# A change to a kernel

A Trainium2 kernel in raw Bass. Each change is traced through the code before it is run; then its result is given, and at the end why.

## The inputs

From the reference program:

~~~python
D_MODEL = 1024
BATCH = 1
SEQ = 512
DEPTH = 2
RET_WIDTH = D_MODEL // 2
RET_HEAD_DIM = 64
RET_HEADS = RET_WIDTH // RET_HEAD_DIM
DIFF_WIDTH = D_MODEL - RET_WIDTH
DIFF_HEAD_DIM = 64
DIFF_V_DIM = 2 * DIFF_HEAD_DIM
DIFF_HEADS = DIFF_WIDTH // DIFF_V_DIM
MIX_WIDTH = RET_WIDTH + DIFF_WIDTH
D_IN_PROJ = 4 * RET_WIDTH + 3 * DIFF_WIDTH
D_FF = -(-8 * D_MODEL // (3 * 256)) * 256
CHUNK = 128
Q_BLOCK = 128
EPS = 1e-6
CTX_LEN = 256
GRID_W = 64
N_MIXERS = 3
HEAD_DIM = 64
N_HEADS = D_MODEL // HEAD_DIM
N_KV_HEADS = max(1, N_HEADS // 4)
NA_WIN_H = 8
NA_WIN_W = 16
NA_QCOLS = 16
NA_KCOLS = NA_QCOLS + NA_WIN_W
SWA_RADIUS = 128
ROPE_THETA = 10000.0
D_FF_2 = ((8 * D_MODEL // 3 + 127) // 128) * 128
CONV_W = 3
RMS_EPS = 1e-6
NEG_INF = -1e30
N_LAYERS_NA = (DEPTH + N_MIXERS - 1) // N_MIXERS
N_LAYERS_SWA = (DEPTH + N_MIXERS - 2) // N_MIXERS
N_LAYERS_GA = (DEPTH + N_MIXERS - 3) // N_MIXERS
_drawn_inputs = setup_inputs
def setup_inputs(seed=0):
    out = dict(first_inputs(seed))
    for name, value in second_inputs(seed + 1).items():
        if name != "x":
            out[name + "_2"] = value
    return out
def setup_inputs(seed=0):
    import zlib
    import numpy as np
    out = dict(_drawn_inputs(seed))
    spreads = {}
    factors = {'ret_norm_g': 4.442,
     'dq_norm_g': 4.166,
     'dk_norm_g': 4.032,
     'lambda_q1': 2.861,
     'diff_norm_g': 3.921,
     'ffn_norm_g': 2.939,
     'ctx_2': 3.268,
     'b_mod_2': 3.475,
     'g_attn_2': 8.0,
     'g_ffn_2': 8.0,
     'na_g_q_2': 8.0,
     'na_g_k_2': 8.0,
     'na_rpb_2': 8.0,
     'swa_g_q_2': 8.0,
     'swa_g_k_2': 21.518,
     'swa_sink_2': 8.0,
     'ffn_conv_b_2': 8.0}
    for name, (base, spread) in spreads.items():
        noise = np.random.default_rng([zlib.crc32(name.encode()), seed]).standard_normal(out[name].shape)
        drawn = base * np.exp(spread * noise) if base else spread * noise
        out[name] = jnp.asarray(drawn.astype(out[name].dtype))
    for name, factor in factors.items():
        out[name] = (out[name] * factor).astype(out[name].dtype)
    return out
~~~

## The kernel

This version passes the check below. Parts that the changes do not touch are left out, as marked.

~~~python
from contextlib import ExitStack
import concourse.bass as bass
from concourse import mybir
import numpy as np
P = 128
D = 1024
KT = D // P
S = 512
C = 256
T2 = S + C
DEPTH = 2
HD = 64
D_FF = 2816
FT = D_FF // P
FH = FT // 2
GRID = 64
ROWS = S // GRID
# ... lines 18 to 21 left out
CTX_AT = S + 2
# ... lines 23 to 29 left out
def _small(name, width):
    SMALL[name] = (sum(w for _, w in SMALL.values()), width)
for _name, _width in (
    ("g_attn", DEPTH * KT), ("g_ffn", DEPTH * KT), ("g_ret", DEPTH), ("g_diff", DEPTH),
    ("g_dqk", DEPTH * 8), ("g_na", 16), ("g_swa", 10), ("decay", DEPTH * 16), ("slope", 4),
    ("sink", 16), ("conv", DEPTH * 2 * FT * 4), ("g2_attn", DEPTH * KT * 2), ("g2_ffn", DEPTH * KT * 2),
    ("b_mod", DEPTH * 48 * 2),
# ... lines 37 to 47 stand in the diff
def lo_part(ph, k):
    tiles = POOL_TILES[ph["kind"]]
# ... lines 50 to 55 stand in the diff
        kw.update(kind=kind, **{k + "0": v for k, v in count.items()})
        phases.append(kw)
    def split_h():
        count["h"] += 1
        count["h_pool"] += len(POOL_TILES[phases[-1]["kind"]])
        count["h_dve"] += KT - len(POOL_TILES[phases[-1]["kind"]])
    def norm(block, layer, which, T):
        add("norm", block=block, layer=layer, which=which, T=T)
        count["norm"] += 1
        split_h()
    def proj(weight, first, units, T, tile0, func="copy"):
        add("proj", weight=weight, first=first, units=units, T=T, tile0=tile0, func=func, K=KT)
        count["unit"] += units
    def normed(weight, first, units, T, tile0, gains):
        add("normed", weight=weight, first=first, units=units, T=T, tile0=tile0, gains=gains, K=KT)
        count["unit"] += units
        count["hn"] += units
    def resid(weight, first, T, gate, K):
        add("resid", weight=weight, first=first, units=KT, T=T, gate=gate, K=K)
        count["unit"] += KT
    def hidden(kind, weight, first, T, layer, half):
        add(kind, weight=weight, first=first, units=2 * FH, T=T, layer=layer, half=half, K=KT)
        count["unit"] += 2 * FH
        count[kind] += FH
    for l in range(DEPTH):
        norm(1, l, "attn", S)
# ... lines 82 to 117 left out
    for ph, after in zip(phases, phases[1:]):
# ... lines 119 to 123 left out
    for n, ph in enumerate(phases):
# ... lines 125 to 133 left out
def segments(T, at=S):
    segs = [(0, 0, S, 0)]
    if T == T2:
        segs.append((S, at, C, 1))
    return segs
def _f_y(n):
    return 2 * (n + 1) if n < 4 else 8 + (n - 3)
def build(nc, d, out):
    phases = schedule()
    total_units = phases[-1]["unit0"]
    with ExitStack() as stack:
        def sem(name):
            return stack.enter_context(nc.semaphore(name))
        top = [nc.sbuf_base]
        names = [0]
        def at(offset, shape, dt=F32, name="t"):
# ... lines 150 to 156 left out
        def sb(name, shape, dt=F32):
            t = at(top[0], shape, dt, name)
            top[0] += nbytes(shape)
            return t
# ... lines 161 to 170 left out
        xT = sb("xT", [P, KT, T2])
        h_at = top[0]
        h_hi = sb("h_hi", [P, KT, T2], F32R)
        h_lo = sb("h_lo", [P, KT, T2], F32R)
        h_size = top[0] - h_at
        w_raw = [sb(f"w_raw{i}", [P, UNIT]) for i in range(2)]
# ... lines 177 to 183 stand in the diff
        zero1 = sb("zero1", [P, 1])
        eps1 = sb("eps1", [P, 1])
# ... lines 186 to 191 stand in the diff
        top[0] += wide_size
        temp_at = top[0]
        temp_size = 4 * nbytes([P, 4 + ACTW])
        top[0] += temp_size
        assert top[0] <= nc.sbuf_usable_end, (top[0], nc.sbuf_usable_end)
        wide = Area(wide_at, wide_size)
        proj = wide("proj", [P, 24, T2])
        proj1 = at(wide_at, [P, 28, S], F32, "proj1")
        wide = Area(wide_at, wide_size)
        a_hi = wide("a_hi", [P, FH, ACTW], F32R)
        a_lo = wide("a_lo", [P, FH, ACTW], F32R)
        wide = Area(wide_at, wide_size)
# ... lines 204 to 210 stand in the diff
        wide = Area(wide_at + nbytes([P, 28, S]), wide_size - nbytes([P, 28, S]))
        mod_w = wide("mod_w", [P, D])
        mod_junk = wide("mod_junk", [P, D])
        silu_c = wide("silu_c", [P, 2, D])
        temp = Area(temp_at, temp_size)
        u_pad = [temp(f"u_pad{i}", [P, 4 + ACTW]) for i in range(2)]
        conv_y = [temp(f"conv_y{i}", [P, ACTW]) for i in range(2)]
        temp = Area(temp_at, temp_size)
        n_sq = [temp(f"n_sq{i}", [P, T2]) for i in range(2)]
# ... lines 220 to 226 stand in the diff
        f_r = [temp(f"f_r{i}", [P, S]) for i in range(2)]
        temp = Area(temp_at, temp_size)
        r_dpos, r_dneg = temp("r_dpos", [P, STRIP]), temp("r_dneg", [P, STRIP])
        temp = Area(temp_at, temp_size)
        glu_g = temp("glu_g", [P, S])
        glu_a = temp("glu_a", [P, S])
# ... lines 233 to 258 left out
        wide = Area(wide_at + nbytes([P, 12, T2]), wide_size - nbytes([P, 12, T2]))
        s_cos, s_sin = wide("s_cos", [P, S]), wide("s_sin", [P, S])
        s_t1, s_t2 = ([wide(f"s_t{n}{i}", [P, S]) for i in range(2)] for n in (1, 2))
        ps = stack.enter_context(nc.psum_tensor("ps", [P, 8 * 512], F32))
        acc = [ps[:, 1024 * i:1024 * i + 1024] for i in range(2)]
# ... lines 264 to 269 stand in the diff
        w_hi_ready = sem("w_hi_ready")
        w_lo_ready = sem("w_lo_ready")
        mm_done = sem("mm_done")
        acc_free = sem("acc_free")
        mod_loaded, mod_step, mod_kept = sem("mod_loaded"), sem("mod_step"), sem("mod_kept")
# ... lines 275 to 287 stand in the diff
        f_sq_ready, f_sum, f_std, f_recip = sem("f_sq_ready"), sem("f_sum"), sem("f_std"), sem("f_recip")
        f_y_ready = sem("f_y_ready")
        tab = {k: sem("tab_" + k) for k in ("retention", "diff", "na", "swa", "rope")}
        sems = {}
        for k, stage in (("r", "retention"), ("d", "diff")):
            sems[k] = {n: sem(f"{stage}_{n}") for n in (
                "staged_act", "staged_dve", "v_turned", "v_kept", "scored", "biased", "negmax",
                "exped", "recip", "probs", "turned", "kept", "summed", "evacuated", "bias", "mask_arg")}
        n_scored, n_biased, n_exped, n_recip2 = sem("n_scored"), sem("n_biased"), sem("n_exped"), sem("n_recip2")
        n_probs, n_turned, n_kept, n_values = sem("n_probs"), sem("n_turned"), sem("n_kept"), sem("n_values")
        n_taken, n_table, n_zeroed = sem("n_taken"), sem("n_table"), sem("n_zeroed")
        n_v_turned, n_v_kept = sem("n_v_turned"), sem("n_v_kept")
        s_scored, s_biased, s_exped, s_recip = sem("s_scored"), sem("s_biased"), sem("s_exped"), sem("s_recip")
        s_probs, s_turned, s_kept, s_values = sem("s_probs"), sem("s_turned"), sem("s_kept"), sem("s_values")
        s_taken, s_v_turned, s_v_kept, s_sunk = sem("s_taken"), sem("s_v_turned"), sem("s_v_kept"), sem("s_sunk")
        rope_mm, rope_a, rope_b, rope_out = sem("rope_mm"), sem("rope_a"), sem("rope_b"), sem("rope_out")
        rpb_loaded, ctx_in = sem("rpb_loaded"), sem("ctx_in")
        stored = sem("stored")
        block = stack.enter_context(nc.Block())
        def begin(eng, names, others=()):
# ... lines 308 to 316 left out
        def wait_lo(eng, ph, k):
            by_pool, count = lo_part(ph, k)
            eng.wait_ge(h_pool if by_pool else h_dve, count)
        def pairs(eng, ph, body, peel=False):
            begin_, end = ph.get("pairs", (0, ph["units"] // 2))
            if begin_ == 0 and (ph["unit0"] == 0 or peel):
                body(0, ph["unit0"] == 0)
                begin_ = 1
            if end - begin_ == 1:
                body(begin_, False)
            elif end > begin_:
                with eng.Fori(begin_, end) as i:
                    body(i, False)
# ... lines 330 to 335 left out
        def mat(i):
            return mats[:, i, :]
        N_INPUTS = 16 * 2
        @block.sync
        def _(sp):
            sp.wait_ge(x_in[2], 16)
            def weights(ph):
                u0 = ph["unit0"]
                def body(i, first):
# ... lines 345 to 388 left out
        def _(pool):
            def split(ph):
                u0, cols = ph["unit0"], ph["K"] * P
                def body(i, first):
# ... lines 393 to 412 left out
            def rope(ph):
                pool.wait_ge(tab["rope"], 32)
                for n in range(ROPE_TILES):
# ... lines 416 to 418 left out
                    pool.tensor_tensor(s_t2[n % 2][:], proj[:, n, 0:S], s_cos[:], ALU.mult).then_inc(rope_b, 1)
            def lo_tiles(ph, source, T):
                for k in POOL_TILES[ph["kind"]]:
                    pool.wait_ge(h_hi_ready, 8 * ph["h0"] + k + 1)
                    pool.tensor_tensor(h_lo[:, k, 0:T], source(k), h_hi[:, k, 0:T].bitcast(F32), ALU.subtract
                                       ).then_inc(h_pool, 1)
# ... lines 425 to 430 left out
                    lo_tiles(ph, lambda k: n_xn[k % 4][:, 0:ph["T"]], ph["T"])
# ... lines 432 to 434 left out
                    lo_tiles(ph, lambda k: proj[:, k, 0:ph["T"]], ph["T"])
# ... lines 436 to 438 left out
        def _(pe):
            def tile_ready(ph, k):
                if ph["K"] == FH:
                    pe.wait_ge(a_lo_ready, BEGUN + ph["glu0"] + ph["conv0"] - FH + k + 1)
                elif ph["fresh"]:
                    wait_lo(pe, ph["fresh"], k)
            def unit(ph, i, par, first, beside=None):
                u0, K = ph["unit0"], ph["K"]
                hidden = ph["K"] == FH
                hi, lo = (h_hi, h_lo) if not hidden else (b_hi, b_lo) if u0 < MOD_UNITS else (a_hi, a_lo)
                segs = segments(ph["T"], CTX_AT if hidden else S)
                pe.wait_ge(w_lo_ready, i * 2 + (u0 + par + 1))
                if not first:
                    pe.wait_ge(acc_free, i * 2 + (u0 + par - 1))
                for k in range(K):
                    if isinstance(i, int) and i + par == 0:
                        tile_ready(ph, k)
                    for w, r, begin, end in ((w_hi, hi, k == 0, False), (w_hi, lo, False, False),
                                             (w_lo, hi, False, k == K - 1)):
                        for to, frm, n, _ in segs:
                            last = pe.matmul(acc[par][:, to:to + n], w[par][:, k * P:k * P + P],
                                             r[:, k, frm:frm + n], start=begin, stop=end)
                    if k == K - 1:
                        last.then_inc(mm_done, 1)
                    if beside is not None:
                        beside(K * par + k)
            def rotate(ph, n):
                pe.wait_ge(hn_out, ph["hn0"] - ROPE_TILES + n + 1)
                if n >= 2:
                    pe.wait_ge(rope_a, n - 1)
                else:
# ... lines 470 to 519 stand in the diff
                pe.wait_ge(acc_free, ph["unit0"])
                with pe.Fori(0, 4) as j:
                    pe.wait_ge(q["staged_act"], j * 1 + (5 * l + 1))
                    pe.wait_ge(q["staged_dve"], j * 2 + (10 * l + 2))
                    def turn_v():
                        for t in range(4):
                            last = pe.transpose(bank(0)[:, t * P:t * P + P], r_v[:, t * P:t * P + P], mat(IDENT))
# ... lines 527 to 625 left out
            def na(ph):
# ... lines 627 to 643 left out
                def turn_v(j, part):
# ... lines 645 to 648 left out
                    for t in range(4 * part, min(4 * part + 4, 9)):
                        frm = 8 * ROWS * t if t < 7 else S + (t - 7) * P
# ... lines 651 to 661 left out
                def values(s):
# ... lines 663 to 670 left out
                    to, tiles = (bank(2)[:, b * P:b * P + P], [KEY_COL[b] // 8, KEY_COL[b] // 8 + 2, 7, 8]) if b < 4 else \
# ... lines 672 to 692 left out
            def swa(ph):
# ... lines 694 to 720 left out
                def turn(s):
# ... lines 722 to 726 left out
                    for hd in range(2):
                        for c in range(5 if 0 < s % 4 < 3 else 4):
                            at_ = (5 * hd + c) * P
# ... lines 730 to 777 left out
        def _(act):
            begin(act, ("kept",))
            for q in range(4):
                act.dma_start(xT[:, 2 * q:2 * q + 2, 0:S], d["x"][:, 2 * q:2 * q + 2, :]).then_inc(x_in[q], 16)
                if q == 0:
                    act.dma_start(mats[:], d["mats"]).then_inc(constants_in, 16)
# ... lines 784 to 786 left out
            def row(ap):
                return ap.rearrange("p (a n) -> p a n", a=1)
            def hi_part(par, loads, K):
                act.wait_ge(w_loaded[par], loads)
                act.activation(w_hi[par][:, 0:K * P], w_raw[par][:, 0:K * P], ACT.Copy).then_inc(w_hi_ready, 1)
# ... lines 792 to 798 left out
            def units_of(ph, body, peel=0):
# ... lines 800 to 802 left out
                def pair(i, K):
                    def split(par):
                        if K is not None:
                            hi_part(par, i * 16 + (8 * u0 + 32), K)
                    body(i, split)
# ... lines 808 to 815 left out
            def resid(ph):
                T, n0 = ph["norm_T"], ph["norm0"]
                if T == T2:
                    act.wait_ge(ctx_in, 16)
                def body(i, split):
                    for par in range(2):
                        act.wait_ge(mm_done, i * 2 + (ph["unit0"] + par + 1))
                        split(par)
                        if T is not None:
                            act.wait_ge(acc_free, i * 2 + (ph["unit0"] + par + 1))
                            if not (isinstance(i, int) and i == 0):
                                act.wait_ge(n_added, i * 2 + (KT * (n0 - 1) + par))
                            act.activation(row(n_sq[par][:, 0:T]), xT[:, bass.ds(i * 2 + par, 1), 0:T],
                                           ACT.Square).then_inc(n_sq_ready, 1)
                units_of(ph, body, peel=0 if T is None else 1)
            def norm(ph):
                n0, T = ph["norm0"], ph["T"]
                if n0 == 0:
# ... lines 834 to 840 stand in the diff
                else:
# ... lines 842 to 849 stand in the diff
                        act.activation(h_hi[:, k, 0:T], n_xn[k % 4][:, 0:T], ACT.Copy).then_inc(h_hi_ready, 1)
                        continue
                    for to, _, w, c in segments(T):
                        shift = mod[:, ph["layer"], 0 if ph["which"] == "attn" else 3, k, c:c + 1]
                        last = act.activation(h_hi[:, k, to:to + w], n_xn[k % 4][:, to:to + w], ACT.Identity,
                                              bias=shift)
                    last.then_inc(h_hi_ready, 1)
            def take_out(ph):
                def body(i, split):
                    for par in range(2):
                        act.wait_ge(mm_done, i * 2 + (ph["unit0"] + par + 1))
                        dst = proj1 if ph["T"] == S and ph["weight"] == "w_in" else proj
                        if ph["weight"] == "na_qkv":
                            act.activation(by_columns(proj[:, bass.ds(i * 2 + (ph["tile0"] + par), 1), 0:S]),
                                           from_rows(acc[par][:, 0:S]), ACT.Copy)
                            act.activation(proj[:, bass.ds(i * 2 + (ph["tile0"] + par), 1), S:T2],
                                           row(acc[par][:, S:T2]), ACT.Copy).then_inc(acc_free, 1)
                            split(par)
                            continue
                        act.activation(dst[:, bass.ds(i * 2 + (ph["tile0"] + par), 1), 0:ph["T"]],
                                       row(acc[par][:, 0:ph["T"]]),
                                       ACT.Silu if ph["func"] == "silu" else ACT.Copy).then_inc(acc_free, 1)
                        split(par)
                units_of(ph, body)
            def head_norm(ph):
                T, h0 = ph["T"], ph["hn0"]
                dst = proj1 if ph["weight"] == "w_in" else proj
                def square(i, par):
                    act.wait_ge(acc_free, i * 2 + (ph["unit0"] + par + 1))
# ... lines 879 to 890 stand in the diff
                        split(par)
                        square(i, par)
                        if par:
                            root(i, 0)
                        elif not (isinstance(i, int) and i == 0):
                            root(i - 1, 1)
                units_of(ph, body, peel=1 if h0 else 2)
                root(ph["units"] // 2 - 1, 1)
            def glu(ph):
                act.wait_ge(acc_free, ph["unit0"])
                def body(f, split):
# ... lines 902 to 907 left out
                    act.activation(b_hi[:, dyn(f), :], row(glu_a[:]), ACT.Copy).then_inc(glu_hi, 1)
                units_of(ph, body)
            def conv(ph):
                n0, T = ph["conv0"], ph["T"]
                W = ACTW if T == T2 else S
                act.wait_ge(acc_free, ph["unit0"])
                def body(f, split):
                    for par in range(2):
                        act.wait_ge(mm_done, f * 2 + (ph["unit0"] + par + 1))
                        split(par)
                        act.wait_ge(conv_step, BEGUN + f * 7 + 7 * n0)
# ... lines 919 to 921 left out
                    act.wait_ge(conv_step, BEGUN + f * 7 + (7 * n0 + 6))
                    act.activation(conv_y[1][:, 0:W], conv_y[1][:, 0:W], ACT.Silu).then_inc(conv_gate, 1)
                    act.wait_ge(conv_step, BEGUN + f * 7 + (7 * n0 + 7))
                    act.activation(a_hi[:, dyn(f), 0:W], row(conv_y[0][:, 0:W]), ACT.Copy).then_inc(conv_hi, 1)
                units_of(ph, body)
            def retention(ph):
                q, l = sems["r"], ph["layer"]
                def stage(j, scored):
                    act.wait_ge(q["scored"], scored)
                    act.activation(row(r_q[:]), proj1[:, bass.ds(j + 8, 1), :], ACT.Copy).then_inc(q["staged_act"], 1)
                def mask(j, hd):
                    act.wait_ge(q["mask_arg"], BEGUN + j * 4 + (20 * l + 2 * hd + 2))
                    act.activation(r_mask[hd][:], r_mask[hd][:], ACT.Exp).then_inc(q["bias"], 1)
# ... lines 935 to 937 left out
                with act.Fori(0, 4) as j:
                    act.wait_ge(q["v_turned"], BEGUN + j + (4 * l + 1))
                    act.wait_ge(q["summed"], BEGUN + j * 8 + 32 * l)
                    act.activation(r_vs[:].rearrange("p t n -> p (t n)"), bank(0), ACT.Copy).then_inc(q["v_kept"], 1)
# ... lines 942 to 998 left out
            def fin1(ph):
# ... lines 1000 to 1002 left out
                def square(n):
# ... lines 1004 to 1028 left out
            def na(ph):
# ... lines 1030 to 1036 left out
                def exp(s):
                    w = S if s % 6 < 4 else C
                    for hd in range(2):
                        act.wait_ge(n_biased, 2 * s + hd + 1)
                        act.activation(n_s[s % 3][:, hd, 0:w], n_s[s % 3][:, hd, 0:w], ACT.Exp,
                                       bias=stats[:, 6 * (s % 3) + hd:6 * (s % 3) + hd + 1], scale=-1.0,
# ... lines 1043 to 1061 left out
            def swa(ph):
# ... lines 1063 to 1070 left out
                def exp(s):
                    w, at_ = width(s) + 1, 6 * (s % 3)
                    for hd in range(2):
                        act.wait_ge(s_biased, 2 * s + hd + 1)
                        act.activation(s_s[s % 3][:, hd, 0:w], s_s[s % 3][:, hd, 0:w], ACT.Exp,
                                       bias=stats[:, at_ + hd:at_ + hd + 1], scale=-1.0,
# ... lines 1077 to 1130 left out
        def _(dve):
            def row(ap):
                return ap.rearrange("p (a n) -> p a n", a=1)
# ... lines 1134 to 1138 left out
            def setup():
                dve.wait_ge(loaded, N_INPUTS)
                for l in range(DEPTH):
                    for m in range(2):
# ... lines 1143 to 1145 left out
                        dve.tensor_tensor_reduce(lam_prod[:], lam_vec[:, 4 * l + 2 * m, :], lam_vec[:, 4 * l + 2 * m + 1, :],
                                                 1.0, 0.0, ALU.mult, ALU.add, lam[:, n:n + 1]).then_inc(lam_step, 1)
# ... lines 1148 to 1157 left out
                dve.tensor_scalar(col("g_na", 0, 8), col("g_na", 0, 8), HD ** -0.5, None, ALU.mult).then_inc(lam_step, 1)
                dve.tensor_scalar(col("g_swa", 0, 8), col("g_swa", 0, 8), HD ** -0.5, None, ALU.mult).then_inc(lam_step, 1)
                dve.tensor_scalar(lgam[:], lgam[:], -1.0, None, ALU.mult).then_inc(lam_step, 1)
                dve.wait_ge(lam_step, 13)
            def modulation(i, u0):
                first = isinstance(i, int) and i == 0 and u0 == 0
# ... lines 1164 to 1180 left out
            def modulation_end():
# ... lines 1182 to 1186 left out
                for l in range(DEPTH):
                    for w, name in enumerate(("g2_attn", "g2_ffn")):
                        dve.scalar_tensor_tensor(
                            out=gs[:, l, w].rearrange("p k c -> p (k c)"),
                            in0=mod[:, l, 1 + 3 * w].rearrange("p k c -> p (k c)"), scalar=1.0,
                            in1=col(name, 16 * l, 16), op0=ALU.add, op1=ALU.mult).then_inc(mod_ready, 1)
                dve.wait_ge(mod_ready, 5)
            def norm(ph):
                n0, T, g = ph["norm0"], ph["T"], ph["h0"]
                w_i = 0 if ph["which"] == "attn" else 1
# ... lines 1197 to 1204 stand in the diff
                    if k >= 4:
                        wait_lo(dve, ph, k - 4)
# ... lines 1207 to 1215 stand in the diff
                        for to, _, w, c in segments(T):
                            last = dve.tensor_scalar(n_xn[k % 4][:, to:to + w], n_xn[k % 4][:, to:to + w],
                                                     shift(k, c), None, ALU.add)
                    last.then_inc(n_xn_ready, 1)
                def lo(k):
                    dve.wait_ge(h_hi_ready, KT * g + k + 1)
                    for to, _, w, c in segments(T):
# ... lines 1223 to 1226 left out
                    last.then_inc(h_dve, 1)
# ... lines 1228 to 1236 left out
            def head_norm(ph):
                T, h0 = ph["T"], ph["hn0"]
                dst = proj1 if ph["weight"] == "w_in" else proj
                def tile(i, par):
                    return dst[:, bass.ds(i * 2 + (ph["tile0"] + par), 1), 0:T]
                def take(i, par):
                    dve.wait_ge(mm_done, i * 2 + (ph["unit0"] + par + 1))
                    if ph["weight"] == "na_qkv":
                        dve.tensor_copy(by_columns(dst[:, bass.ds(i * 2 + (ph["tile0"] + par), 1), 0:S]),
                                        from_rows(acc[par][:, 0:S]))
                        dve.tensor_copy(dst[:, bass.ds(i * 2 + (ph["tile0"] + par), 1), S:T2],
# ... lines 1248 to 1276 stand in the diff
                    dve.wait_ge(ctx_in, 16)
                if T is not None:
                    dve.wait_ge(a_lo_ready, BEGUN + ph["glu0"] + ph["conv0"])
                    dve.memset(n_sum_sq[:, 0:T], 0.0).then_inc(n_added, 1)
                def body(i, first):
                    if ph["unit0"] < MOD_UNITS:
                        modulation(i, ph["unit0"])
                    for par in range(2):
# ... lines 1285 to 1296 left out
                        if T is not None and not (isinstance(i, int) and i + par == 0):
                            before = KT * (n0 - 1) + par
                            dve.wait_ge(n_sq_ready, i * 2 + (KT * n0 + par))
                            dve.wait_ge(n_added, i * 2 + before)
                            dve.tensor_tensor(n_sum_sq[:, 0:T], n_sum_sq[:, 0:T], n_sq[1 - par][:, 0:T], ALU.add
                                              ).then_inc(n_added, 1)
                pairs(dve, ph, body, T is not None)
            def glu(ph):
                n0 = ph["glu0"]
                with dve.Fori(0, FH) as f:
# ... lines 1307 to 1309 left out
                    dve.wait_ge(a_lo_ready, BEGUN + f + n0)
                    dve.tensor_tensor(glu_a[:], acc[1][:, 0:S], glu_g[:], ALU.mult).then_inc(acc_free, 1)
                    dve.wait_ge(glu_hi, f + (n0 + 1))
                    dve.tensor_tensor(b_lo[:, bass.ds(f, 1), :], row(glu_a[:]),
                                      b_hi[:, bass.ds(f, 1), :].bitcast(F32), ALU.subtract).then_inc(a_lo_ready, 1)
            def conv(ph):
                n0, T, l = ph["conv0"], ph["T"], ph["layer"]
# ... lines 1317 to 1392 left out
            def diff(ph):
# ... lines 1394 to 1397 left out
                def bias(j, b):
# ... lines 1399 to 1494 left out
                    dve.tensor_tensor(h_lo[:, n, 0:ph["T"]], proj[:, n, 0:ph["T"]],
                                      h_hi[:, n, 0:ph["T"]].bitcast(F32), ALU.subtract).then_inc(h_dve, 1)
            def na(ph):
# ... lines 1498 to 1501 left out
                def bias(s):
# ... lines 1503 to 1510 left out
                    for hd in range(2):
                        table = n_bias[:, hd, MASK_KIND[b], :] if b < 4 else n_bias[:, 0, 0, 2 * P:4 * P]
                        at_ = 6 * (s % 3) + hd
                        dve.tensor_tensor_reduce(n_s[s % 3][:, hd, 0:w], bank(4 + 2 * (s % 2) + hd, w), table, -1.0, -NEG,
                                                 ALU.add, ALU.min, stats[:, at_:at_ + 1]).then_inc(n_biased, 1)
                def probs(s):
                    w, at_ = S if s % 6 < 4 else C, 6 * (s % 3)
# ... lines 1518 to 1551 left out
            def swa(ph):
# ... lines 1553 to 1557 left out
                def bias(s):
                    tile, b = divmod(s, 4)
                    w, frm = width(s), (P, 0, 0, 5 * P)[b]
# ... lines 1561 to 1566 left out
                    for hd in range(2):
                        at_ = 6 * (s % 3) + hd
# ... lines 1569 to 1571 left out
                def probs(s):
                    w, at_ = width(s), 6 * (s % 3)
# ... lines 1574 to 1576 left out
                    for hd in range(2):
                        dve.tensor_scalar(s_s[s % 3][:, hd, 0:w], s_s[s % 3][:, hd, 0:w], stats[:, at_ + 4 + hd:at_ + 5 + hd],
                                          None, ALU.mult).then_inc(s_probs, 1)
                def take_out(tile):
                    dve.wait_ge(s_values, 8 * tile + 8)
                    dve.tensor_copy(proj[:, tile, 0:S], bank(3)).then_inc(s_taken, 1)
# ... lines 1583 to 1624 left out
                    swa(ph)
                elif kind == "fin2":
                    fin2(ph)
def constants():
    p = np.arange(P)[:, None]
# ... lines 1630 to 1636 stand in the diff
    mats[:, MEAN1024] = 1 / D
    rot = np.zeros((P, P), np.float32)
    for h in range(2):
        for i in range(HD // 2):
# ... lines 1641 to 1646 stand in the diff
        c = 16 * b + qc
        first = np.clip(c - 8, 0, GRID - 16)
        key = KEY_COL[b] + np.arange(32).reshape(4, 8)
        ok = (key[None] >= first[:, None, None]) & (key[None] < first[:, None, None] + 16)
        mask[:, kind] = np.where(ok, 0.0, NEG)[:, :, None, :]
    k = np.arange(P)[None, :]
    before = np.where(k >= p, 0.0, NEG)
    after = np.where(k <= p, 0.0, NEG)
# ... lines 1655 to 1664 left out
def lay_out(i):
    def units(w):
        L, K, N = w.shape
# ... lines 1668 to 1705 left out
    conv = np.concatenate([i["ffn_conv_w_2"], i["ffn_conv_b_2"][:, None]], 1)
    conv = conv.reshape(DEPTH, 4, 2, FT, P).transpose(4, 0, 3, 2, 1)
    two = lambda v: np.repeat(cols(v), 2, 1)
# ... lines 1709 to 1722 left out
    for n, (_, width) in SMALL.items():
# ... lines 1724 to 1740 left out
~~~

## The check

Each version is built for the chip and then run in the instruction-level simulator with its race detector on. The run must end, and the outputs must be finite and agree with the reference within bounds. A version can fail by a data race, a semaphore race, a deadlock, NaN or inf, wrong values, a read of memory that it has not written, or a refusal by the build. The simulator fills memory that was never written with NaN and refuses most reads of bytes that still belong to an earlier tile.

## Change 1, to the kernel above

~~~diff
--- before.py
+++ after.py
@@ -37,11 +37,11 @@
 ):
     _small(_name, _width)
 NSMALL = sum(w for _, w in SMALL.values())
-IDENT, MEAN64, MEAN128, MEAN1024, ROT = range(5)
+IDENT, MEAN64, MEAN128, MEAN1024, ROT, PACK, SPREAD64, SPREAD128 = 0, 1, 2, 3, 4, 5, 6, 8
 MOD_UNITS = 2 * DEPTH * 48
 BEGUN = 1
 ROPE_TILES = 10
-ROPE_AT = {3: 0, 4: 1, 9: 2, 10: 3, 12: 4, 13: 5, 15: 6}
+ROPE_AT = {6: 0, 7: 1, 9: 2, 10: 3, 12: 4, 13: 5, 15: 6}
 KEY_COL = [0, 8, 24, 32]
 MASK_KIND = [0, 1, 1, 2]
 POOL_TILES = {"norm": (2, 4, 6), "fin1": (0, 1, 2, 4, 6), "fin2": (0, 2, 4, 6)}
@@ -50,6 +50,11 @@
     if k in tiles:
         return True, ph["h_pool0"] + tiles.index(k) + 1
     return False, ph["h_dve0"] + [t for t in range(KT) if t not in tiles].index(k) + 1
+def groups(T):
+    if T == S:
+        return [(g, g * P, P, S * (g // 2) + P * (g % 2), 0, P) for g in (0, 2, 1, 3)]
+    return [(0, 0, 2 * P, 0, 0, 2 * P), (2, S, 2 * P, S, 0, P),
+            (1, 2 * P, 2 * P, 2 * P, 0, 2 * P), (3, S, 2 * P, S + P, P, P)]
 def schedule():
     phases, count = [], {"unit": 0, "norm": 0, "hn": 0, "glu": 0, "conv": 0, "h": 0, "h_pool": 0, "h_dve": 0}
     def add(kind, **kw):
@@ -177,7 +182,7 @@
         w_hi = [sb(f"w_hi{i}", [P, UNIT], F32R) for i in range(2)]
         w_lo = [sb(f"w_lo{i}", [P, UNIT], F32R) for i in range(2)]
         small = sb("small", [P, NSMALL])
-        mats = sb("mats", [P, 5, P])
+        mats = sb("mats", [P, 10, P])
         mod = sb("mod", [P, DEPTH, 6, KT, 2])
         gs = sb("gs", [P, DEPTH, 2, KT, 2])
         mod_sum = sb("mod_sum", [P, 2])
@@ -186,6 +191,8 @@
         lgam = sb("lgam", [P, DEPTH * 16 + 2])
         lam = sb("lam", [P, 16])
         stats = sb("stats", [P, 24])
+        n_rs = sb("n_rs", [P, 2 * P])
+        hn_rs = [sb(f"hn_rs{i}", [P, 2 * P]) for i in range(2)]
         pace = sb("pace", [P, 4])
         wide_at = top[0]
         wide_size = nbytes([P, 24, T2])
@@ -204,7 +211,6 @@
         b_hi = wide("b_hi", [P, FH, S], F32R)
         b_lo = wide("b_lo", [P, FH, S], F32R)
         wide = Area(wide_at, wide_size)
-        n_rstd = wide("n_rstd", [P, T2])
         n_xn = [wide(f"n_xn{i}", [P, T2]) for i in range(4)]
         lam_vec = wide("lam_vec", [P, DEPTH * 4, HD])
         lam_prod = wide("lam_prod", [P, HD])
@@ -220,7 +226,6 @@
         n_sum_sq = temp("n_sum_sq", [P, T2])
         temp = Area(temp_at, temp_size)
         hn_sq = [temp(f"hn_sq{i}", [P, T2]) for i in range(2)]
-        hn_r = [temp(f"hn_r{i}", [P, T2]) for i in range(2)]
         temp = Area(temp_at, temp_size)
         d_s_more = [temp(f"d_s{i}", [P, S]) for i in (6, 7)]
         f_sq = [temp(f"f_sq{i}", [P, S]) for i in range(2)]
@@ -264,6 +269,16 @@
         sums = [ps[:, 2048 + 1024 * i:3072 + 1024 * i] for i in range(2)]
         def bank(i, n=512):
             return ps[:, 512 * i:512 * i + n]
+        def packed(T):
+            return P if T == S else 2 * P
+        def halves(ap):
+            return ap.rearrange("p a (b n) -> p (a b) n", b=2)
+        def spread_out(T):
+            if T == S:
+                return sums[0].rearrange("p (a n) -> p a n", a=2)[:, :, 0:2 * P]
+            return sums[0][:, 0:T].rearrange("p (a n) -> p a n", a=2)
+        n_packed = bank(7, 2 * P)
+        hn_packed = [bank(6 + i, 2 * P) for i in range(2)]
         loaded = sem("loaded")
         ready = sem("ready")
         w_loaded = [sem(f"w_loaded{i}") for i in range(2)]
@@ -275,13 +290,13 @@
         silu_c_ready, mod_ready = sem("silu_c_ready"), sem("mod_ready")
         lam_step, lam_exp = sem("lam_step"), sem("lam_exp")
         n_sq_ready, n_sum, n_std = sem("n_sq_ready"), sem("n_sum"), sem("n_std")
-        n_recip, n_xn_ready, n_scaled, n_added = sem("n_recip"), sem("n_xn_ready"), sem("n_scaled"), sem("n_added")
+        n_recip, n_cast, n_xn_ready, n_scaled, n_added = sem("n_recip"), sem("n_cast"), sem("n_xn_ready"), sem("n_scaled"), sem("n_added")
         h_hi_ready = sem("h_hi_ready")
         h_pool, h_dve = sem("h_pool"), sem("h_dve")
         x_in = [sem(f"x_in{i}") for i in range(4)]
         constants_in, table_in = sem("constants_in"), sem("table_in")
         hn_sq_ready, hn_sum, hn_std = sem("hn_sq_ready"), sem("hn_sum"), sem("hn_std")
-        hn_recip, hn_out = sem("hn_recip"), sem("hn_out")
+        hn_recip, hn_cast, hn_out = sem("hn_recip"), sem("hn_cast"), sem("hn_out")
         a_lo_ready = sem("a_lo_ready")
         conv_step, conv_gate, conv_hi = sem("conv_step"), sem("conv_gate"), sem("conv_hi")
         conv_zero, glu_hi = sem("conv_zero"), sem("glu_hi")
@@ -470,50 +485,78 @@
                     pe.wait_ge(hn_std, ph["hn0"])
                 pe.matmul(bank(6 + n % 2), mat(ROT), proj[:, n, 0:S], start=True, stop=True).then_inc(rope_mm, 1)
             def units_beside_rotations(ph):
+                tail = ends[0]
+                ends[0] = None
                 def beside(at_):
+                    tail(at_)
                     if at_ in ROPE_AT:
                         rotate(ph, ROPE_AT[at_])
                 for par in range(2):
                     unit(ph, 0, par, False, beside)
             def plain_units(ph):
+                tail = ends[0]
+                ends[0] = None
                 def body(i, first):
                     for par in range(2):
-                        unit(ph, i, par, first)
-                pairs(pe, ph, body, ph["fresh"] is not None or ph["K"] == FH)
+                        unit(ph, i, par, first, tail if isinstance(i, int) and i + par == 0 else None)
+                pairs(pe, ph, body, ph["fresh"] is not None or ph["K"] == FH or tail is not None)
+            def pack(to, select, square, T, begin=True, end=True):
+                return [pe.matmul(to[32 * g:32 * g + 32, 0:w], mats[:, PACK, select:select + 32],
+                                  square[:, frm:frm + w], start=begin, stop=end) for g, frm, w, _, _, _ in groups(T)]
+            def spread(select, r, T):
+                return [pe.matmul(sums[0][:, to:to + w], mats[g // 2 * HD:g // 2 * HD + HD, select + g % 2, :],
+                                  r[g // 2 * HD:g // 2 * HD + HD, frm:frm + w], start=True, stop=True)
+                        for g, _, _, to, frm, w in groups(T)]
             def head_sum(ph, n, par):
                 pe.wait_ge(hn_sq_ready, n + (ph["hn0"] + 1))
-                for to, _, w, _ in segments(ph["T"]):
-                    last = pe.matmul(sums[par][:, to:to + w], mat(MEAN64), hn_sq[par][:, to:to + w],
-                                     start=True, stop=True)
-                last.then_inc(hn_sum, 1)
+                for mm in pack(hn_packed[par], 0, hn_sq[par], ph["T"]):
+                    mm.then_inc(hn_sum, 1)
+            def head_cast(ph, n, par):
+                pe.wait_ge(hn_recip, n + (ph["hn0"] + 1))
+                if not isinstance(n, int) or n + ph["hn0"] > 0:
+                    pe.wait_ge(hn_out, n + ph["hn0"])
+                for mm in spread(SPREAD64, hn_rs[par], ph["T"]):
+                    mm.then_inc(hn_cast, 1)
+            ends = [None]
             def normed_units(ph):
-                first = ph["unit0"] == 0
-                unit(ph, 0, 0, first)
+                first, n = ph["unit0"] == 0, ph["units"]
+                unit(ph, 0, 0, first, ends[0])
                 unit(ph, 0, 1, first)
                 head_sum(ph, 0, 0)
-                if ph["units"] > 2:
-                    with pe.Fori(1, ph["units"] // 2) as i:
-                        unit(ph, i, 0, False)
-                        head_sum(ph, i * 2 - 1, 1)
-                        unit(ph, i, 1, False)
-                        head_sum(ph, i * 2, 0)
-                head_sum(ph, ph["units"] - 1, 1)
+                def pair(i):
+                    unit(ph, i, 0, False)
+                    head_sum(ph, i * 2 - 1, 1)
+                    head_cast(ph, i * 2 - 2, 0)
+                    unit(ph, i, 1, False)
+                    head_sum(ph, i * 2, 0)
+                    head_cast(ph, i * 2 - 1, 1)
+                if n > 2:
+                    pair(1)
+                    with pe.Fori(2, n // 2) as i:
+                        pair(i)
+                def tail(k):
+                    if k == 2:
+                        head_sum(ph, n - 1, 1)
+                        head_cast(ph, n - 2, 0)
+                    if k == 5:
+                        head_cast(ph, n - 1, 1)
+                ends[0] = tail
             def norm(ph):
-                n0, segs = ph["norm0"], segments(ph["T"])
-                def add_up(square, begin, end):
-                    for to, _, w, _ in segs:
-                        last = pe.matmul(sums[0][:, to:to + w], mat(MEAN1024), square[:, to:to + w],
-                                         start=begin, stop=end)
-                    return last
+                n0, T = ph["norm0"], ph["T"]
                 if n0 == 0:
                     for k in range(KT):
                         pe.wait_ge(n_sq_ready, k + 1)
-                        add_up(n_sq[k % 2], k == 0, k == KT - 1).then_inc(n_sum, 1)
+                        for mm in pack(n_packed, 32, n_sq[k % 2], T, k == 0, k == KT - 1):
+                            mm.then_inc(n_sum, 1)
                 else:
                     pe.wait_ge(n_added, KT * n0)
-                    add_up(n_sum_sq, True, False)
+                    pack(n_packed, 32, n_sum_sq, T, True, False)
                     pe.wait_ge(n_sq_ready, KT * n0 + KT)
-                    add_up(n_sq[1], False, True).then_inc(n_sum, 1)
+                    for mm in pack(n_packed, 32, n_sq[1], T, False, True):
+                        mm.then_inc(n_sum, 1)
+                pe.wait_ge(n_recip, n0 + 1)
+                for mm in spread(SPREAD128, n_rs, T):
+                    mm.then_inc(n_cast, 1)
             def retention(ph):
                 q = sems["r"]
                 l = ph["layer"]
@@ -834,7 +877,7 @@
                     for k in range(KT):
                         act.wait_ge(x_in[k // 2], 16)
                         if k >= 2:
-                            act.wait_ge(n_sum, k - 1)
+                            act.wait_ge(n_sum, 4 * (k - 1))
                         act.activation(n_sq[k % 2][:, 0:T], xT[:, k, 0:T], ACT.Square).then_inc(n_sq_ready, 1)
                     for par in range(2):
                         hi_part(par, 16, KT)
@@ -842,8 +885,8 @@
                     act.activation(stats[:, 20:21], eps1[:], ACT.Sqrt).then_inc(table_in, 1)
                     act.wait_ge(table_in, n0)
                     act.wait_ge(mm_done, ph["unit0"])
-                act.wait_ge(n_sum, 8 + n0)
-                act.activation(n_rstd[:, 0:T], sums[0][:, 0:T], ACT.Sqrt, bias=eps1[:]).then_inc(n_std, 1)
+                act.wait_ge(n_sum, 4 * (8 + n0))
+                act.activation(n_rs[:, 0:packed(T)], n_packed[:, 0:packed(T)], ACT.Sqrt, bias=eps1[:]).then_inc(n_std, 1)
                 for k in range(KT):
                     act.wait_ge(n_xn_ready, KT * n0 + k + 1)
                     if ph["block"] == 1 or k in POOL_TILES["norm"]:
@@ -879,12 +922,9 @@
                     act.activation(row(hn_sq[par][:, 0:T]), dst[:, bass.ds(i * 2 + (ph["tile0"] + par), 1), 0:T],
                                    ACT.Square).then_inc(hn_sq_ready, 1)
                 def root(i, par):
-                    act.wait_ge(hn_sum, i * 2 + (h0 + par + 1))
-                    if isinstance(i, int):
-                        act.wait_ge(hn_out, max(2 * i + h0 + par - 1, h0))
-                    else:
-                        act.wait_ge(hn_out, i * 2 + (h0 + par - 1))
-                    act.activation(hn_r[par][:, 0:T], sums[par][:, 0:T], ACT.Sqrt, bias=eps1[:]).then_inc(hn_std, 1)
+                    act.wait_ge(hn_sum, i * 8 + 4 * (h0 + par + 1))
+                    act.activation(hn_rs[par][:, 0:packed(T)], hn_packed[par][:, 0:packed(T)], ACT.Sqrt, bias=eps1[:]
+                                   ).then_inc(hn_std, 1)
                 def body(i, split):
                     for par in range(2):
                         act.wait_ge(mm_done, i * 2 + (ph["unit0"] + par + 1))
@@ -1197,8 +1237,8 @@
                 if n0 == 0:
                     dve.wait_ge(constants_in, 32)
                 dve.wait_ge(n_std, n0 + 1)
-                dve.reciprocal(n_rstd[:, 0:T], n_rstd[:, 0:T]).then_inc(n_recip, 1)
-                dve.wait_ge(n_recip, n0 + 1)
+                dve.reciprocal(n_rs[:, 0:packed(T)], n_rs[:, 0:packed(T)]).then_inc(n_recip, 1)
+                dve.wait_ge(n_cast, 4 * (n0 + 1))
                 def shift(k, c):
                     return mod[:, ph["layer"], 3 * w_i, k, c:c + 1]
                 def normed(k):
@@ -1207,9 +1247,14 @@
                     for to, _, w, c in segments(T):
                         gain = col("g_" + ph["which"], KT * ph["layer"] + k) if ph["block"] == 1 else \
                             gs[:, ph["layer"], w_i, k, c:c + 1]
-                        last = dve.scalar_tensor_tensor(
-                            out=n_xn[k % 4][:, to:to + w], in0=xT[:, k, to:to + w], scalar=gain,
-                            in1=n_rstd[:, to:to + w], op0=ALU.mult, op1=ALU.mult)
+                        if T == S:
+                            last = dve.scalar_tensor_tensor(
+                                out=halves(row(n_xn[k % 4][:, 0:S])), in0=halves(row(xT[:, k, 0:S])), scalar=gain,
+                                in1=spread_out(T), op0=ALU.mult, op1=ALU.mult)
+                        else:
+                            last = dve.scalar_tensor_tensor(
+                                out=n_xn[k % 4][:, to:to + w], in0=xT[:, k, to:to + w], scalar=gain,
+                                in1=sums[0][:, to:to + w], op0=ALU.mult, op1=ALU.mult)
                     if ph["block"] == 2 and k in POOL_TILES["norm"]:
                         last.then_inc(n_scaled, 1)
                         dve.wait_ge(n_scaled, 3 * (n0 - 2 * DEPTH) + k // 2)
@@ -1248,29 +1293,36 @@
                                         row(acc[par][:, S:T2])).then_inc(acc_free, 1)
                     else:
                         dve.tensor_copy(tile(i, par), row(acc[par][:, 0:T])).then_inc(acc_free, 1)
+                def invert(i, par):
+                    dve.wait_ge(hn_std, i * 2 + (h0 + par + 1))
+                    r = hn_rs[par][:, 0:packed(T)]
+                    dve.reciprocal(r, r).then_inc(hn_recip, 1)
                 def scale(i, par):
-                    dve.wait_ge(hn_std, i * 2 + (h0 + par + 1))
-                    dve.reciprocal(hn_r[par][:, 0:T], hn_r[par][:, 0:T]).then_inc(hn_recip, 1)
-                    dve.wait_ge(hn_recip, i * 2 + (h0 + par + 1))
-                    dve.scalar_tensor_tensor(out=tile(i, par), in0=tile(i, par),
+                    dve.wait_ge(hn_cast, i * 8 + 4 * (h0 + par + 1))
+                    dve.scalar_tensor_tensor(out=halves(tile(i, par)), in0=halves(tile(i, par)),
                                              scalar=dcol(ph["gains"][0], i * 2 + (ph["gains"][1] + par)),
-                                             in1=row(hn_r[par][:, 0:T]), op0=ALU.mult, op1=ALU.mult
+                                             in1=spread_out(T), op0=ALU.mult, op1=ALU.mult
                                              ).then_inc(hn_out, 1)
                 beside = ph["unit0"] < MOD_UNITS
+                last = ph["units"] // 2 - 1
                 if beside:
                     modulation(0, ph["unit0"])
                 take(0, 0)
                 take(0, 1)
-                scale(0, 0)
-                if ph["units"] > 2:
-                    with dve.Fori(1, ph["units"] // 2) as i:
+                invert(0, 0)
+                if last:
+                    with dve.Fori(1, last + 1) as i:
                         if beside:
                             modulation(i, ph["unit0"])
                         take(i, 0)
+                        invert(i - 1, 1)
+                        scale(i - 1, 0)
+                        take(i, 1)
+                        invert(i, 0)
                         scale(i - 1, 1)
-                        take(i, 1)
-                        scale(i, 0)
-                scale(ph["units"] // 2 - 1, 1)
+                invert(last, 1)
+                scale(last, 0)
+                scale(last, 1)
             def resid(ph):
                 T, n0 = ph["norm_T"], ph["norm0"]
                 if T == T2:
@@ -1630,7 +1682,7 @@
     j = np.arange(STRIP)[None, :]
     dist = (j - (S - P) - p).astype(np.float32)
     strips = np.stack([np.maximum(dist, 0), np.maximum(-dist, 0), np.abs(dist)])
-    mats = np.zeros((P, 5, P), np.float32)
+    mats = np.zeros((P, 10, P), np.float32)
     mats[:, IDENT] = np.eye(P)
     mats[:, MEAN64] = np.kron(np.eye(2), np.full((HD, HD), 1 / HD))
     mats[:, MEAN128] = 1 / P
@@ -1641,6 +1693,12 @@
             rot[h * HD + HD // 2 + i, h * HD + i] = -1.0
             rot[h * HD + i, h * HD + HD // 2 + i] = 1.0
     mats[:, ROT] = rot
+    mats[0:HD, PACK, 0] = mats[HD:P, PACK, 1] = 1 / HD
+    mats[:, PACK, 32] = 1 / D
+    mats[:, PACK, 64] = 1 / P
+    for g in range(4):
+        mats[32 * g, SPREAD64 + g % 2, 0:HD] = mats[32 * g + 1, SPREAD64 + g % 2, HD:P] = 1
+        mats[32 * g, SPREAD128 + g % 2] = 1
     mask = np.zeros((P, 3, 4, ROWS, 8), np.float32)
     qc = np.arange(P) // HD * 8 + np.arange(P) % 8
     for kind, b in enumerate((0, 1, 3)):
~~~

### Trace

1. Hunks in diff order.
- Constants: `PACK, SPREAD64, SPREAD128 = 5, 6, 8`; `ROPE_AT` moves its first two rotations from 3, 4 to 6, 7.
- `groups(T)`: four column groups.
- `mats` 5 to 10 planes; new SBUF `n_rs`, `hn_rs[2]`; `n_rstd` and `hn_r` go.
- PSUM views: `n_packed` bank 7, `hn_packed` banks 6 and 7, `spread_out` on banks 4 and 5.
- Semaphores `n_cast`, `hn_cast`.
- PE: `pack`, `spread`, `head_cast`, and `ends`, a tail carried into the next phase.
- ACT: thresholds times 4, roots into the small buffers.
- DVE: in1 from PSUM, `invert` split from `scale`.
- Host constants.

2. Geometry, T = 512. `pack` puts square columns 128g..128g+127 in PSUM rows 32g..32g+31, columns 0:128. `spread` sends g=0 to column 0, g=1 to 128, g=2 to 512, g=3 to 640. `spread_out` takes `[:, :, 0:2 * P]` of two 512 blocks, so tokens 0..255 meet 0..255 and tokens 256..511 meet 512..767. `halves` gives [P,2,256]. The shapes match.

3. Geometry, T = 768. g=0 and g=1 cover 0..255 and 256..511. Groups 2 and 3 both pack 512..767, and spread 512..639 from r columns 0:128 and 640..767 from 128:256. `spread_out` is [P,2,384] over 0..767. Complete.

4. Constants. `PACK` column 0 averages rows 0..63 and column 1 rows 64..127, giving rows 32g and 32g+1. `SPREAD64 + g % 2` has ones at rows 32g and 32g+1. The lhsT slice for g=3 is rows 64..127 of plane 7, whose nonzero rows are only 96 and 97; g=1 takes rows 0..63, with 32 and 33. `SPREAD128` planes 8, 9 have one row per group; column 32 holds 1/D. Unused packed rows hold 0, become 1/sqrt(eps) = 1000 and are multiplied by 0. No NaN and the values are right.

5. Matmul legality. `pack` outputs start at 0/32/64/96 with 32 columns; `spread` operands start at 0 or 64 with 64 rows. The Trainium skill's TensorE page allows those tile positions. Its PSUM page warns of two row tiles in one bank: row tile 0 writes only bank 4 (g=0,1) and row tile 64 only bank 5 (g=2,3). `start=True` for g=1 clears bits in bank 4 but not the data of g=0. Pack groups use separate quadrants, so the accumulation over k in `norm` survives. Closed.

6. Counts. First norm: 8 packs of 4 make 32; ACT waits `4 * (8 + n0)` = 32, and for k=2 it waits 4. Norm 1 adds 4: 36. `n_cast` is 4 per norm, with wait `4 * (n0 + 1)`. Head tile 0: `4 * (h0 + 1)`; tile 3 with i=1, par=1: 8 + 4(h0+2) = 4(h0+4). All agree.

7. Can `hn_rs[par]` be overwritten while PE reads it, now that the `hn_out` wait in `root` is gone? PE order for i=2: unit, sum(3), cast(2), unit, sum(4), cast(3). Root of tile 4 waits for sum(4), which is behind cast(2), the last reader of slot 0. Matmuls complete in program order by the TensorE page, so the wait covers it. Tile 5's sum follows cast(3). At the tail, with n=8, sum(7) follows cast(5). Closed.

8. `hn_packed[par]` against ACT: sum(4) waits `hn_sq_ready` 5+hn0. ACT issues root(2) before square(4), and its queue is FIFO. Moreover cast(2), before sum(4) on PE, waits `hn_recip` for tile 2, which follows that root. For the odd slot, cast(3) likewise comes before sum(5). Closed.

9. Banks 4 and 5: cast(n) waits `hn_out >= n + hn0`, which is the scale of tile n-1. For tile 0 with hn0=0 it waits `hn_recip`, incremented on DVE after the norm's reads. Can that prove those reads complete? DVE `take`/`invert` need units that needed all h tiles, built from those `n_xn` results. Closed.

10. Deadlock, middle trip i=2. DVE: take(4), invert(3), scale(2), take(5), invert(4), scale(3). cast(2) needs recip of 2 (previous trip) and scale(1) (previous trip). invert(3) needs root(3), which needs sum(3), issued before cast(2). cast(3) needs invert(3) and scale(2). invert(4) needs root(4) and so sum(4), issued before cast(3). No cycle.

11. Tail, n=8. DVE leaves the loop after scale(5), then invert(7), scale(6), scale(7). invert(7) needs sum(7), which PE issues after k=2 of the next phase's unit 0. That unit needs weights whose hi split ACT makes at `split(0)` before root(7), and an acc freed by `take`. cast(6) then needs scale(5); cast(7) at k=5 needs invert(7) and scale(6). It proceeds. `plain_units` peels i=0 when `tail is not None`, so `tail` is called. Which phase follows each normed phase, and any `pairs` key, stand in lines left out.

12. Loop bounds: `pe.Fori(2, n // 2)` would be empty for n=4. The gain widths (`g_dqk` 8 per layer, `g_na` 16) suggest 8 and 16 units, so bounds 4 and 8. The schedule lines are left out.

13. Rotations write banks 6 and 7. Tail sum is at 2 and casts at 2 and 5, rotations at 6 and later. `pe.wait_ge(hn_std, ph["hn0"])` guards n below 2: every root has read its bank. Scale(last,1) reads banks 4 and 5 only. This explains the move in `ROPE_AT`.

14. `n_packed` in bank 7 is new for norm. The first pack waits `n_added >= KT * n0`, whose DVE adds depend on ACT squares inside the residual phase, after attention. `n_rs` is rewritten by ACT after a later `n_sum`, behind the earlier spread on PE. Closed.

15. Aliases: `n_xn` now starts at `wide_at`. Its first write follows `n_cast`, behind the residual matmuls on PE, so `b_hi`/`a_hi` reads are over. `lam_vec` moves 3072 bytes lower; the lines that order setup with the projections are left out. SBUF grows by 2560 + 1024 + 2048 = 5632 bytes; `UNIT`, `ACTW` and lines 161 to 170 are missing, so no total can be formed.

16. Operands: `scalar_tensor_tensor` has one PSUM tensor, in1, and SBUF in0; legal by the PSUM page. ACT reads fp32 PSUM into SBUF. PE reads `n_rs` and `hn_rs` from SBUF. `hn_rs` columns 0:packed(T) are written on all 128 partitions.

17. Riskiest access: DVE reading banks 4 and 5 in the last `scale`, against the next stage's PE writes. Within the norms it is closed by `pe.wait_ge(hn_out, n + ph["hn0"])`; the attention entry waits are left out. No printed line fails, so the forecast is a pass.

Verdict before the run: it passes the check (chance of passing: 79 in 100).

### Result

The version passed the check.

## Why change 1 passed

A near version failed with a data race:

~~~text
PsumBankConflict: PSUM bank conflict (core 0): PE WRITE(ps) and the earlier PE WRITE(ps) both use PSUM bank 4, partitions 0-31, and nothing orders them: the earlier instruction is PE instruction #33 and engine PE is only synchronized with PE instructions through #32. PSUM collision: two Tensor Engine matmuls from different row tiles (stationary operands at SBUF partitions 0 and 32, tiling mode 32x128) write the same PSUM bank quadrant (partitions 0-127 and 0-127) without ordering. The PE array runs different row tiles of one tiling mode concurrently; on trn2 this is NRT error 1004 (PSUM_COLLISION) at 4 or more fp32 columns per matmul and silently wrong sums at 1-2 columns.
[cut]
~~~

From that version to this one (the hunks that bear on the fault; 11 others are left out):

~~~diff
--- before.py
+++ after.py
@@ -51,15 +51,11 @@
         return True, ph["h_pool0"] + tiles.index(k) + 1
     return False, ph["h_dve0"] + [t for t in range(KT) if t not in tiles].index(k) + 1
-def spread(T):
-    w, out = T // 4, []
-    for g in range(4):
-        to, end = g * w, g * w + w
-        for a, b in ((to, min(end, S)), (max(to, S), end)):
-            if a < b:
-                out.append((g, a, a - to, b - a))
-    return out
+def groups(T):
+    if T == S:
+        return [(g, g * P, P, S * (g // 2) + P * (g % 2), 0, P) for g in (0, 2, 1, 3)]
+    return [(0, 0, 2 * P, 0, 0, 2 * P), (2, S, 2 * P, S, 0, P),
+            (1, 2 * P, 2 * P, 2 * P, 0, 2 * P), (3, S, 2 * P, S + P, P, P)]
 def schedule():
-    phases, count = [], {"unit": 0, "norm": 0, "hn": 0, "glu": 0, "conv": 0, "h": 0, "h_pool": 0, "h_dve": 0,
-                     "n_cast": 0, "hn_cast": 0}
+    phases, count = [], {"unit": 0, "norm": 0, "hn": 0, "glu": 0, "conv": 0, "h": 0, "h_pool": 0, "h_dve": 0}
     def add(kind, **kw):
         kw.update(kind=kind, **{k + "0": v for k, v in count.items()})
@@ -276,6 +270,14 @@
         def bank(i, n=512):
             return ps[:, 512 * i:512 * i + n]
-        n_packed = bank(7, T2 // 4)
-        hn_packed = [bank(6 + i, T2 // 4) for i in range(2)]
+        def packed(T):
+            return P if T == S else 2 * P
+        def halves(ap):
+            return ap.rearrange("p a (b n) -> p (a b) n", b=2)
+        def spread_out(T):
+            if T == S:
+                return sums[0].rearrange("p (a n) -> p a n", a=2)[:, :, 0:2 * P]
+            return sums[0][:, 0:T].rearrange("p (a n) -> p a n", a=2)
+        n_packed = bank(7, 2 * P)
+        hn_packed = [bank(6 + i, 2 * P) for i in range(2)]
         loaded = sem("loaded")
         ready = sem("ready")
@@ -500,7 +502,10 @@
                 pairs(pe, ph, body, ph["fresh"] is not None or ph["K"] == FH or tail is not None)
             def pack(to, select, square, T, begin=True, end=True):
-                w = T // 4
                 return [pe.matmul(to[32 * g:32 * g + 32, 0:w], mats[:, PACK, select:select + 32],
-                                  square[:, g * w:g * w + w], start=begin, stop=end) for g in range(4)]
+                                  square[:, frm:frm + w], start=begin, stop=end) for g, frm, w, _, _, _ in groups(T)]
+            def spread(select, r, T):
+                return [pe.matmul(sums[0][:, to:to + w], mats[g // 2 * HD:g // 2 * HD + HD, select + g % 2, :],
+                                  r[g // 2 * HD:g // 2 * HD + HD, frm:frm + w], start=True, stop=True)
+                        for g, _, _, to, frm, w in groups(T)]
             def head_sum(ph, n, par):
                 pe.wait_ge(hn_sq_ready, n + (ph["hn0"] + 1))
@@ -511,7 +516,6 @@
                 if not isinstance(n, int) or n + ph["hn0"] > 0:
                     pe.wait_ge(hn_out, n + ph["hn0"])
-                for g, to, frm, w in spread(ph["T"]):
-                    pe.matmul(sums[0][:, to:to + w], mats[32 * g:32 * g + 32, SPREAD64, :],
-                              hn_rs[par][32 * g:32 * g + 32, frm:frm + w], start=True, stop=True).then_inc(hn_cast, 1)
+                for mm in spread(SPREAD64, hn_rs[par], ph["T"]):
+                    mm.then_inc(hn_cast, 1)
             ends = [None]
             def normed_units(ph):
@@ -552,7 +556,6 @@
                         mm.then_inc(n_sum, 1)
                 pe.wait_ge(n_recip, n0 + 1)
-                for g, to, frm, w in spread(T):
-                    pe.matmul(sums[0][:, to:to + w], mats[32 * g:32 * g + 32, SPREAD128, :],
-                              n_rs[32 * g:32 * g + 32, frm:frm + w], start=True, stop=True).then_inc(n_cast, 1)
+                for mm in spread(SPREAD128, n_rs, T):
+                    mm.then_inc(n_cast, 1)
             def retention(ph):
                 q = sems["r"]
@@ -1689,6 +1697,7 @@
     mats[:, PACK, 32] = 1 / D
     mats[:, PACK, 64] = 1 / P
-    mats[0:P:32, SPREAD64, 0:HD] = mats[1:P:32, SPREAD64, HD:P] = 1
-    mats[0:P:32, SPREAD128] = 1
+    for g in range(4):
+        mats[32 * g, SPREAD64 + g % 2, 0:HD] = mats[32 * g + 1, SPREAD64 + g % 2, HD:P] = 1
+        mats[32 * g, SPREAD128 + g % 2] = 1
     mask = np.zeros((P, 3, 4, ROWS, 8), np.float32)
     qc = np.arange(P) // HD * 8 + np.arange(P) % 8
~~~

The easiest place to break is the matmul set that broadcasts the packed roots back into `sums[0]`, which is banks 4 and 5. The rule is in the Trainium skill's PSUM page and in the message: matmuls from different row tiles of one tiling mode may not write one bank quadrant without ordering, and issue order on PE does not supply that.

The near version sliced `mats[32 * g:32 * g + 32, SPREAD64, :]` and likewise `SPREAD128`, giving row tiles 0, 32, 64 and 96. With T = 512, all four wrote 128 columns each into bank 4. The message names bank 4, stationary partitions 0 and 32, mode 32x128. The pair is likely g=0 and g=1 of the first norm, which follows its 32 pack matmuls.

The passing version slices 64 rows, `mats[g // 2 * HD:g // 2 * HD + HD, select + g % 2, :]`, so only row tiles 0 and 64 exist. `groups` sends them apart: `S * (g // 2) + P * (g % 2)` puts g=0,1 in bank 4 and g=2,3 in bank 5. For T = 768 the starts 0, 256 and 512, 640 do the same. Two groups now share a row tile, so the planes `select + g % 2` hold ones for only one group of each pair. `spread_out` then reads the split layout.

On a chip. No chip run of this version is shown, and a pass in the simulator leaves that open.

The trace in hindsight. Step 5 decided it: row tile 0 writes only bank 4 and row tile 64 only bank 5, and steps 2 to 4 show the layout and constants match. Step 13's "This explains the move" is a guess: at slots 3 and 4 the last `head_sum`, at 2, would already have been issued. Step 17 ranks the last `scale` read as riskiest, whereas the near run failed on the writes that step 5 covers. Steps 11, 12, 15 and 17 left doubts on omitted lines: the phase after each normed phase, unit counts, the SBUF total, `lam_vec` and attention entry waits. The pass settles these for this version under the check.

To carry over. When a matmul's contraction is cut to slices of fewer than 128 partitions, list each matmul's stationary start partition and tiling mode beside its output bank, and check that unordered matmuls from different row tiles of one tiling mode never share a bank quadrant, for every T.
